# A change to a kernel

A Trainium2 kernel in Tile. Each change is traced through the code before it is run; then its result is given, and at the end why.

## The inputs

From the reference program:

~~~python
D_MODEL = 1024
BATCH = 1
SEQ = 1024
DEPTH = 2
N_MIXERS = 2
N_ATTN_LAYERS = (DEPTH + 1) // 2
N_HGRN_LAYERS = DEPTH // 2
ATT_HEADS = 16
ATT_HEAD_DIM = 64
ATT_KV_HEADS = 2
Q_LORA_RANK = 256
IDX_HEADS = 8
IDX_DIM = 128
INDEX_TOPK = 256
Q_BLOCK = 128
ATT_KV_DIM = ATT_KV_HEADS * ATT_HEAD_DIM
ATT_IN_DIM = Q_LORA_RANK + 2 * ATT_KV_DIM + IDX_DIM + IDX_HEADS
HGRN_EXPAND = 128
HGRN_HEADS = D_MODEL // HGRN_EXPAND
HGRN_F_DIM = HGRN_HEADS * HGRN_EXPAND
HGRN_V_DIM = D_MODEL // HGRN_HEADS
HGRN_CHUNK = 64
HGRN_IN_DIM = 2 * HGRN_F_DIM + D_MODEL + D_MODEL
D_FF = -(-8 * D_MODEL // (3 * 256)) * 256
ROPE_THETA = 500000.0
ATT_ROT_DIM = ATT_HEAD_DIM // 4
IDX_ROT_DIM = IDX_DIM // 4
DEEPNORM_ALPHA = (2 * DEPTH) ** 0.25
DEEPNORM_BETA = (8 * DEPTH) ** -0.25
LN_EPS = 1e-5
RMS_EPS = 1e-6
kernel_name = "dsa_hgrn2_interleaved_deepnorm"
~~~

The reference program's inputs, by name, type and shape:

~~~text
x: float32 [1, 1024, 1024]
positions: int32 [1, 1024]
att_w_in: float32 [1, 1024, 648]
att_g_cq: float32 [1, 256]
att_w_uq: float32 [1, 256, 1024]
att_w_iq: float32 [1, 256, 1024]
att_g_ik: float32 [1, 128]
att_b_ik: float32 [1, 128]
att_w_o: float32 [1, 1024, 1024]
hgrn_lb_logits: float32 [2, 1024]
hgrn_w_in: float32 [1, 1024, 4096]
hgrn_g_norm: float32 [1, 128]
hgrn_w_o: float32 [1, 1024, 1024]
ffn_w_gate: float32 [2, 1024, 2816]
ffn_w_up: float32 [2, 1024, 2816]
ffn_w_down: float32 [2, 2816, 1024]
ln_g: float32 [2, 2, 1024]
ln_b: float32 [2, 2, 1024]
~~~

## The kernel

This version passes the check below. Parts that the changes do not touch are left out, as marked.

~~~python
import math
from contextlib import ExitStack, contextmanager, nullcontext
from itertools import chain, islice
from statistics import NormalDist
import numpy as np
import concourse.bass as bass
from concourse import mybir
F32 = mybir.dt.float32
F32R = mybir.dt.float32r
BF16 = mybir.dt.bfloat16
F16 = mybir.dt.float16
I32 = mybir.dt.int32
# ... lines 13 to 16 left out
PSUM = bass.MemoryType.PSUM
P = 128
T = 1024
D = 1024
NT = T // P
KD = D // P
DFF = 2816
NFF = DFF // P
ALPHA = 4.0**0.25
# ... lines 26 to 32 left out
    rest = decimal.Decimal("0.159154943091895335768883763372514362034459645740456448747667")
    parts = []
    for _ in range(4):
        e = math.floor(math.log2(float(rest)))
        scale = decimal.Decimal(2) ** (11 - e)
# ... lines 38 to 42 left out
def at(h, n=1):
    k = 2 * (h % 4) + h // 4
    return slice(k * n, (k + 1) * n)
def weave(*steps):
    steps = [iter(x) for x in steps]
    while steps:
        steps = [x for x in steps if next(x, steps) is not steps]
class Core:
# ... lines 51 to 53 left out
        self.small, self.kd = pools["small"], pools["kd"]
        self.big = self.wa = self.gbp = None
        self.ident = ident
        self.resid = self.hold = None
        self.n = 0
    @contextmanager
    def psum(self):
        tc = self.tc
        with (
            tc.tile_pool(name=self.name("psA"), bufs=4, space=PSUM, reuse_waits="tile") as self.psA,
            tc.tile_pool(name=self.name("psB"), bufs=2, space=PSUM, reuse_waits="tile") as self.psB,
            tc.tile_pool(name=self.name("psC"), bufs=2, space=PSUM, reuse_waits="tile") as self.psC,
        ):
            yield
    def name(self, s):
        self.n += 1
        return f"{s}_{self.n}"
    def tile(self, pool, shape, dt, tag, **kw):
        return pool.tile(shape, dt, tag=tag, name=self.name(tag), **kw)
# ... lines 73 to 78 left out
    def mm3(self, out, a, b, first, last, **kw):
        mm = self.nc.tensor.matmul
        mm(out, a[0], b[0], start=first, stop=False, **kw)
        mm(out, a[0], b[1], start=False, stop=False, **kw)
        mm(out, a[1], b[0], start=False, stop=last, **kw)
    def rsqrt(self, x, n, scale, eps, tag, eng=None):
        v = eng or self.nc.vector
        h, y, t = (self.tile(self.small, [P, max(n, 4)], F32, tag + x)[:, :n] for x in "hyt")
        v.tensor_scalar(h, x, scale, eps, op0=ALU.mult, op1=ALU.add)
        v.tensor_scalar(y.bitcast(I32), h.bitcast(I32), -0.5, 1597463007.0, op0=ALU.mult, op1=ALU.add)
        for _ in range(3):
# ... lines 90 to 92 left out
        return y
    def pin(self, ins):
        return self.tc.keep_in_program_order(ins)
# ... lines 96 to 102 stand in the diff
        for i, t in enumerate(ts):
            r = self.resid[:, t, :]
            st = self.tile(self.small, [P, 2, 6], F32, "lnst")
            for c in range(2):
                v.bn_stats(st[:, c, :], r[:, c * 512 : (c + 1) * 512])
            v.bn_aggr(mv[:, i, :], st.rearrange("p a b -> p (a b)"))
            yield
        rs = self.rsqrt(mv[:, :, 1], n, 1.0, LN_EPS, "ln")
        yield
        for i, t in enumerate(ts):
# ... lines 113 to 118 stand in the diff
    def rope_load(self, wp, pos, inv):
        pt = self.tile(wp, [P, NT], I32, "pos")
        it = self.tile(wp, [P, 16], F32, "inv")
        self.nc.sync.dma_start(pt, pos)
        self.nc.sync.dma_start(it, inv.partition_broadcast(P))
        return pt, it
    def rope_tables(self, cp, wp, pt, it):
# ... lines 126 to 139 left out
        turns = self.tile(wp, [P, 7, n], F32, "q")
# ... lines 141 to 152 left out
        for i, off in enumerate((0.25, 0.0)):
# ... lines 154 to 165 left out
    def rope(self, eng, pool, tag, x, tabs):
# ... lines 167 to 174 left out
        lo, hi = (..., slice(0, h)), (..., slice(h, 2 * h))
        eng.tensor_tensor(x[lo], x[lo], tmp[hi], op=ALU.subtract)
        eng.tensor_tensor(x[hi], x[hi], tmp[lo], op=ALU.add)
    def split(self, hi, lo, x):
        self.nc.scalar.copy(hi, x)
        self.nc.vector.tensor_tensor(lo, x, hi.bitcast(F32), op=ALU.subtract)
    ORDER = (1, 5, 6, 7, 2, 3, 4)
    GROUPS = ((1, 2), (5, 6), (7, 3), (4,))
    PAIRS = ((0, 2), (1, 3), (4, 6), (5, 7))
    @contextmanager
# ... lines 185 to 198 stand in the diff
    def ps_m(self):
        return self.tile(self.ps, [P, 512], F32, self.banks[0])
# ... lines 201 to 207 stand in the diff
        if p == 0:
            x = self.xslot(g, (P, 2, m, 4, 512), F32R)
            for i, o in enumerate(self.GROUPS[g]):
                self.X[o] = x, i
        x = self.X[n][0]
        return tuple(x[:, c, :, :, p * P : (p + 1) * P] for c in range(2))
    def x_in(self, n, part, k, cols):
        x, i = self.X[n]
        return x[:, part, i, k, cols]
    def features(self, pool, p, rows, off):
# ... lines 218 to 226 left out
        four = lambda x: x.rearrange("p n (k c) -> p n k c", k=4)
        sub = lambda o, a, b: v.tensor_tensor(o, a, b, op=ALU.subtract)
        yield
        hi, lo = self.x_out(p, 1)
# ... lines 231 to 236 left out
        def put(n, x):
            hi, lo = self.x_out(p, n)
# ... lines 239 to 249 left out
        if defer:
            self.owed.append(lambda: put(4, t4))
# ... lines 252 to 258 stand in the diff
            for i, x in enumerate(terms):
# ... lines 260 to 274 stand in the diff
        self.split2([x[:, c, i, :, p * P : (p + 1) * P] for c in range(2)], y.rearrange("p (k c) -> p k c", k=4))
    def row_sums(self, rows, both, eng):
        (a1, _), (b1, b2), (s5, s6) = ((x[:, :512], x[:, 512:]) for x in (*rows, both))
        eng.tensor_tensor(s5, b1, a1, op=ALU.subtract)
        eng.tensor_tensor(s6, s5, b2, op=ALU.subtract)
# ... lines 280 to 322 stand in the diff
        for n in (1, 5, 7, 4):
            self.x_out(0, n)
        pairs = [[self.resid[:, t, :] for t in ts] for ts in self.PAIRS]
# ... lines 326 to 340 stand in the diff
        self.srcs = list(srcs)
        self.ops = {}
# ... lines 343 to 345 left out
            self.weights(n, self.ops)
            yield
# ... lines 348 to 356 stand in the diff
        hi, lo = parts
        self.nc.scalar.copy(hi, x)
        ins = (eng or self.nc.vector).tensor_tensor(lo, x, hi.bitcast(F32), op=ALU.subtract)
        if self.hold is not None:
            self.behind(ins, self.hold)
    def weights(self, n, ops):
# ... lines 363 to 372 left out
        elif n == 6:
            src = self.s2
            v.tensor_tensor(src, a11, src, op=ALU.subtract)
        elif n == 7:
            src = a21
            v.tensor_tensor(src, a21, a11, op=ALU.subtract)
# ... lines 379 to 393 stand in the diff
            dst = bank[onto or n]
            for k in range(4):
                a = tuple(cur[n][:, i, k * P : (k + 1) * P] for i in range(2))
                b = tuple(self.x_in(n, i, k, cols) for i in range(2))
                self.mm3(dst, a, b, k == 0 and onto is None, False, skip_group_check=True)
            if n == 1:
                nc.scalar.copy(u, dst)
            elif n == 6:
                add(u, u, dst)
                add(e, u, bank[5])
            elif n == 2:
                c[11] = dst
            else:
                ij = {7: 22, 3: 12, 4: 21}.get(n)
                if ij:
                    c[ij] = out(ij)
# ... lines 410 to 419 stand in the diff
    def unit(self, pool, c, tags):
        ops, more, spare = {}, len(self.raws) > 0, self.spare
        def new(tag, bufs=1):
            return self.tile(pool, [P, 512], F32, tag, bufs=bufs)
        if spare is None:
            cols = slice(0, 512)
            done = self.products(cols, c, new("u"), new("e"), lambda ij: new(*tags))
        else:
# ... lines 428 to 430 left out
            cols = slice(256, 512)
            done = self.products(cols, c, *self.half_slots(1))
# ... lines 433 to 451 left out
        for i, (wt, _) in enumerate(pairs):
# ... lines 453 to 496 left out
    def ffn_in(self, wd, more=()):
        nc, v = self.nc, self.nc.vector
        hs, wt = self.last_parts(NFF // 2)
        with self.tc.tile_pool(name=self.name("fa"), bufs=1, reuse_waits="tile") as pool:
# ... lines 501 to 526 left out
    def last(self, joint, hs, wt, wd, gb, nxt, out=None):
        nc, v = self.nc, self.nc.vector
        nq = len(hs)
        lo, hi = slice(0, 512), slice(512, 1024)
        half = range(4)
# ... lines 532 to 535 left out
        with self.tc.tile_pool(name=self.name("la"), bufs=1, reuse_waits="tile") as pool:
            def fetch(raw, n, q):
                w = {1: (0, lo), 2: (1, lo), 3: (1, hi)}.get(n)
                nc.sync.dma_start(raw[:, 0, :], hs[q][n])
# ... lines 540 to 546 stand in the diff
                if i >= len(items):
                    return
# ... lines 549 to 553 left out
                parts = [self.w_slot(n) for n in ns] or [self.tile(pool, [P, 2, 512], F32R, f"p{c}") for c in "hl"]
# ... lines 555 to 575 left out
            def products(n, banks, onto=False, stop=nq, ticks=(1, 1)):
                i0 = items.index((n, 0))
                for q in range(stop):
                    prepare(i0 + q + 2)
                    for m in half:
                        product(n, q, m, banks[m], q == 0 and not onto)
                    if n != 1 and q % 3 == 2:
                        while more and next(more[0], self) is self:
# ... lines 584 to 596 stand in the diff
            products(1, b)
            u = self.xslot(0, (P, 16, 512))
            spare = [u[:, 4 + 2 * i : 6 + 2 * i] for i in range(6)]
            if held:
                xs = [self.xslot(g, (P, 4, 2, 2, 512), F32R) for g in (1, 2)]
                more.append(hold())
# ... lines 603 to 608 left out
            wide = []
# ... lines 610 to 620 left out
            def rescale(pieces, y, wait=0):
                for _ in range(wait):
# ... lines 623 to 667 left out
            if out:
# ... lines 669 to 673 left out
                for m in half:
# ... lines 675 to 678 left out
                    p = next(p for p in (2, 3) if 4 + m in self.PAIRS[p])
                    rs, mv = self.norm_scale([stats[4 + m]])
                    self.norm_out(rows[4 + m], mv[:, 0, 0:1], rs[:, 0:1], wide, out(4 + m))
                return
            few = 2
            products(4, b, True, nq - few, ticks=pace)
# ... lines 685 to 691 stand in the diff
                        product(4, q, m - 4, b[m - 4], False)
                    add(rows[m][:, lo], b[m - 4])
                    count(m, 0)
            pairs = [[rows[m] for m in self.PAIRS[p]] for p in (2, 3)]
            half, sums = self.first_half(), []
            step = lambda x, n=1: weave(islice(x, n))
            scale, mv = self.norm_scale([stats[m] for p in (2, 3) for m in self.PAIRS[p]])
            self.hold = self.root
            for p, rs in zip((2, 3), pairs):
                for i in range(2):
                    k = 2 * (p - 2) + i
                    self.norm_row(p + 4 * i, rs[i], mv[:, k, 0:1], scale[:, k : k + 1], wide, self.root)
                sums.append(self.row_sums(rs, self.sum_slot(pool, p), self.nc.vector))
                step(first)
            step(half, 2)
# ... lines 707 to 722 left out
        self.behind(self.nc.vector.scalar_tensor_tensor(r, r, mean, wide[0], op0=ALU.subtract, op1=ALU.mult), root)
        self.nc.scalar.activation(r, r, AF.Copy, scale=scale)
# ... lines 725 to 727 left out
        v.scalar_tensor_tensor(r, r, mean, wide[0], op0=ALU.subtract, op1=ALU.mult)
# ... lines 729 to 732 left out
        scale, mv = self.norm_scale(stats[:4])
        root = self.root
        yield
        pairs = [[rows[m] for m in self.PAIRS[p]] for p in range(2)]
        sums = []
# ... lines 738 to 764 left out
    def hgrn_in(self, hs, lbl, gn, lvl):
        with self.tc.tile_pool(name="hg", bufs=1, reuse_waits="tile") as pool:
            self.hg = pool
            self.hgrn_consts(pool, lbl, gn, lvl)
            NH = 8
# ... lines 770 to 787 left out
        for n, _ in self.unit(self.hg, vg, ("vg", 3)):
# ... lines 789 to 817 left out
    def hgrn_consts(self, pool, lbl, gn, lvl):
        nc, v, gp = self.nc, self.nc.vector, self.nc.gpsimd
        NH = 8
# ... lines 821 to 844 left out
    def scores(self, h, s, qf, chunks):
        nc, v, gp, pool, lv = self.nc, self.nc.vector, self.nc.gpsimd, self.hg, self.lv
        HB = 512
        NB = HB // P
# ... lines 849 to 851 left out
        pairs = lambda x: x.rearrange("p t (n j) -> p t n j", j=2)
        chunked = lambda x, i: pairs(x.rearrange("p (t c) -> p t c", c=P)[:, 2 * i : 2 * i + 2])
        at = self.tile(pool, [P, NB, P], F32, f"at{s}")
# ... lines 855 to 872 left out
        tot, rest = f, self.tile(pool, [P, HB], F32, f"tt{s}")
        for lev in range(1, 8):
            H = 1 << (lev - 1)
# ... lines 876 to 899 left out
    def finish(self, h, vg, chunks, out):
        nc, v, gp, pool = self.nc, self.nc.vector, self.nc.gpsimd, self.hg
        HB = 512
        NB = HB // P
# ... lines 904 to 950 left out
        for s in range(2):
            on = self.tile(pool, [P, NB, P], F32, "kt")
            scale = rs[:, s * NB : (s + 1) * NB].rearrange("p (n o) -> p n o", o=1).to_broadcast([P, NB, P])
            v.tensor_tensor(on, pos[s], scale, op=ALU.mult)
            pt = self.ps_y()
            for n in range(NB):
                nc.tensor.transpose(pt[:, n * P : (n + 1) * P], on[:, n, :], self.ident)
# ... lines 958 to 980 stand in the diff
                tc.tile_pool(name="cs", bufs=1) as csp,
                tc.tile_pool(name="at", bufs=1, reuse_waits="tile") as tp,
                tc.tile_pool(name="aw", bufs=1) as ap,
                self.psum(),
            ):
                self.att_in(ap, csp, tp, x)
            rp = ctx.enter_context(tc.tile_pool(name="res", bufs=1, reuse_waits="tile"))
            self.resid = self.tile(rp, [P, NT, D], F32, "resid")
# ... lines 989 to 994 stand in the diff
                tc.tile_pool(name="psT", bufs=2, space=PSUM, reuse_waits="tile") as s.psT,
# ... lines 996 to 1002 stand in the diff
    PLAN = [(0.5, 1), (0, 0.9), (0.5, 0.9), (0.5, 0.9), (0.1, 0.7), (0, 1.1), (0, 0), (0, 0)]
    LATE = [10, 3, 3, 6, 8, 5, 13]
    def att_in(self, ap, csp, tp, x):
        nc, v, gp, s = self.nc, self.nc.vector, self.nc.gpsimd, self.att
# ... lines 1007 to 1009 left out
        def load_x(t):
            xin[t] = self.tile(tp, [P, D], F32, "xin", bufs=2)
            for c in (slice(0, 512), slice(512, D)) if t == 0 else (slice(0, D),):
# ... lines 1013 to 1015 left out
        wq, wk = [
            [tuple(self.tile(ap, [P, 1024], F32R, f"{n}{c}{k}") for c in "hl") for k in range(2)]
            for n in ("w_uq", "w_iq")
# ... lines 1019 to 1025 stand in the diff
        win = [raw(k, IN) for k in range(KD)]
        for k in range(KD):
            nc.sync.dma_start(win[k], a["w_in"][k])
        load_x(1)
        pos, inv = self.rope_load(tp, a["pos"], a["inv"])
# ... lines 1031 to 1035 left out
        def part(h, l, r):
            nc.scalar.copy(h, r)
            v.tensor_tensor(l, r, h.bitcast(F32), op=ALU.subtract)
        def feature(t):
            h = self.tile(tp, [P, KD, P], F32R, "xsh", bufs=2)
            l = self.tile(tp, [P, KD, P], F32R, "xsl", bufs=2)
            for i in range(2):
                ps = self.ps_c().rearrange("p (k c) -> p k c", k=4)
# ... lines 1044 to 1054 left out
        wide, short = self.rope_tables(csp, tp, pos, inv)
# ... lines 1056 to 1127 left out
            h, l = (self.tile(tp, [P, 2, 2, P], F32R, f"cq{x}", bufs=2) for x in "hl")
# ... lines 1129 to 1177 left out
        s.idx_ps, s.fetch = self.ps_c, gp
        s.held = {4: [], 5: []}
        s.index, s.find, s.stored = self.indexes(), self.searches(), -1
        steps = iter(self.STEPS)
        def advance():
# ... lines 1183 to 1189 stand in the diff
        S = (j + 1) * P
        return (1, S) if S <= 512 else (2, S // 2)
    def index(self, j):
        nc, v, gp, s = self.nc, self.nc.vector, self.nc.gpsimd, self.att
        bp = s.sel
        nch, n = self.chunks(j)
# ... lines 1196 to 1202 stand in the diff
        its = [] if held else [load(0)]
        for h in range(8):
            if h % 2 == 0 and h < 6 and not held:
                its.append(load(h // 2 + 1))
            w = s.wi[:, j, h : h + 1]
            for c in range(nch):
                kr = slice(c * n, (c + 1) * n)
                ps = s.idx_ps()[:, :n]
                it = tuple(x[:, h % 2, :] for x in its[h // 2]) if not held else tuple(held[h // 4][:, i, h % 4, :] for i in range(2))
# ... lines 1212 to 1236 left out
    ROUNDS = 10
# ... lines 1238 to 1240 left out
        gp, s = self.nc.gpsimd, self.att
# ... lines 1242 to 1252 left out
        gp.iota(rows, [[0, 1]], base=0, channel_multiplier=1)
        gp.tensor_scalar(s.kept, rows, 2 * self.UNIT, -(3 * TOPK + 2 * (P - 1)) * self.UNIT, op0=ALU.mult, op1=ALU.add)
    def search(self, js):
        nc, v, gp, s = self.nc, self.nc.vector, self.nc.gpsimd, self.att
        bp = s.sel
# ... lines 1258 to 1260 left out
        z = self.tile(bp, [P, T], F32, "za")
        st, mv, sd = small("sst" if js[0] < 7 else "sc5", 2, 2, 6), small("smv", 2, 2), small("ssd")
        for i, (j, sc) in enumerate(zip(js, scs)):
# ... lines 1264 to 1270 left out
        wide, half = small("wide", 1), small("half", self.ROUNDS)
        v.tensor_tensor(wide, sd[:, 0:1], sd[:, 1:2], op=ALU.max)
        v.tensor_scalar(half, s.halves[:, : self.ROUNDS], wide, None, op0=ALU.mult)
        cnt, rej, at = (small(x, bufs=2) for x in ("cnt", "rej", "at"))
# ... lines 1275 to 1290 left out
        for i, (j, sc) in enumerate(zip(js, scs)):
# ... lines 1292 to 1306 left out
        for i, sc in enumerate(scs):
# ... lines 1308 to 1312 left out
        row, whole = self.tile(bp, [1, P], F32, "row"), self.tile(bp, [1, 1], I32, "whole")
        yield
        self.pin(nc.sync.dma_start(row, bad[:, 0:1]))
        for _ in range(2):
# ... lines 1317 to 1322 left out
        with self.tc.If(gp.value_load(whole, min_val=0, max_val=2 * P) > 0):
# ... lines 1324 to 1326 left out
    def search_all(self, js, scs, z):
        gp, s = self.nc.gpsimd, self.att
        ts, tt = gp.tensor_scalar, gp.tensor_tensor
        work = self.tile(s.sel, [P, 7, 2], F32, "work")
        keys, keys2, cand, sign, word, cnt, least = (work[:, i, :] for i in range(7))
# ... lines 1332 to 1347 left out
        for bit in range(31, -1, -1):
            part, step = full[bit < 16], float(1 << bit % 16)
# ... lines 1350 to 1358 left out
        for i, (j, sc) in enumerate(zip(js, scs)):
# ... lines 1360 to 1367 left out
            while d < n:
                gp.tensor_copy(b[:, :d], a[:, :d])
                tt(b[:, d:], a[:, d:], a[:, : n - d], op=ALU.add)
                a, b, d = b, a, 2 * d
            ts(a, a, room, None, op0=ALU.is_le)
            ts(b, sc, th, None, op0=ALU.is_equal)
            tt(a, a, b, op=ALU.mult)
# ... lines 1375 to 1384 stand in the diff
            h, l = oh[k // 4][:, k % 4, :], ol[k // 4][:, k % 4, :]
            r = self.resid[:, k, :]
            nc.scalar.copy(h, r)
            v.tensor_tensor(l, r, h.bitcast(F32), op=ALU.subtract)
            wo.append((h, l))
# ... lines 1390 to 1397 stand in the diff
            gp.affine_select(diag, diag, [[-1, P]], ALU.is_ge, BIG, base=0, channel_multiplier=1)
        s.idx_ps, s.fetch = lambda: self.tile(s.psI, [P, 512], F32, "I"), nc.sync
        late, outs, norms = [], [], []
        def tick():
            for e in list(late):
# ... lines 1403 to 1406 left out
            for x in (outs, norms):
                if x and next(x[0], self) is self:
                    x.pop(0)
# ... lines 1410 to 1421 stand in the diff
                sm = self.tile(bp, [P, 8], F32, "sm", bufs=2)
                for h in range(8):
                    if j < 2:
                        if h % (4 // (j + 1)) == 0:
                            self.heads(bp, j, gi, range(h, h + 4 // (j + 1)), s.bias[j], po, sm)
                    elif j < self.WIDE:
                        self.head(bp, j, gi, h, s.bias[j], po, sm)
                    else:
                        ps.append(self.weighted(bp, j, gi, h, s.bias[j], sm))
                    if (j, gi) == (0, 1):
                        load(h)
                    if (j, gi) == (1, 0):
                        prepare(h)
# ... lines 1435 to 1441 stand in the diff
                            owed[i] -= 1
                            next(gen, None)
                    if len(ps) == 2:
                        if h % 4 == 1:
                            accs.append(self.tile(s.psO, [P, 512], F32, "O"))
                        self.mix(bp, j, gi, h // 2 % 2, ps, accs[-1])
                        ps = []
# ... lines 1449 to 1451 left out
                late.append([wait, lambda j=j, gi=gi, po=po, sm=sm, o=(oth, otl): self.heads_out(bp, j, gi, po, sm, *o)])
            if j < NT - 1:
                late.append([self.LATE[j], lambda j=j, o=(oth, otl): outs.append(self.att_out(j, o, wo))])
            while 2 <= j + 1 < NT and j + 1 not in s.done:
                next(s.index, None)
                next(s.find)
        for e in late:
            e[1]()
# ... lines 1460 to 1466 stand in the diff
        for i in range(2):
            nc.sync.dma_start(qt[64 * i : 64 * i + 64].bitcast(F32), self.att.qds[j][hh // 8, i, hh // 4 % 2])
        return qt
    WIDE = 6
    def values(self):
        s = self.att
        slots = ["sc0"] * 2 + ["sc5"] * 2 + ["za"] * 4
        wide = {x: self.tile(s.sel, [P, slots.count(x), 2, P], F32R, x) for x in dict.fromkeys(slots)}
# ... lines 1475 to 1486 left out
    def mix(self, bp, j, gi, i, ps, acc):
        nc, v, s = self.nc, self.nc.vector, self.att
        o = acc[:, i * 256 : (i + 1) * 256]
        for k0 in range(0, j + 1, 2):
            m = min(2, j + 1 - k0)
            pt = self.tile(s.psT, [P, 512], F32, "T")
            for k in range(m):
# ... lines 1494 to 1500 stand in the diff
            nc.scalar.copy(hi[:, :n], pt[:, :n])
            v.tensor_tensor(lo[:, :n], pt[:, :n], hi[:, :n].bitcast(F32), op=ALU.subtract)
            for k in range(m):
                for x in (hi, lo):
                    y = x[:, k * 256 : (k + 1) * 256]
                    first, last = k0 + k == 0 and x is hi, k0 + k == j and x is lo
                    nc.tensor.matmul(o, s.vhl[k0 + k][:, gi, :], y, start=first, stop=last)
    def both(self, i, accs):
# ... lines 1509 to 1517 left out
    def heads(self, bp, j, gi, hs, bias, po, sm):
# ... lines 1519 to 1522 left out
        ps = self.tile(s.psL, [P, 512], F32, "L").rearrange("p (h c) -> p h c", h=n)
        for i, h in enumerate(hs):
            self.fetch(bp, j, gi, h)
            for x in range(2):
                nc.tensor.matmul(ps[:, i, :], s.qt[:, h % 4, :], s.ks[gi][x][:, :S], start=x == 0, stop=x == 1)
        for i, h in enumerate(hs):
            least = self.tile(bp, [P, 1], F32, "nm", bufs=6)
            v.tensor_tensor_reduce(p[:, i, :], ps[:, i, :], bias, 1.0, 3.0e38, ALU.add, ALU.min, accum_out=least)
            nc.scalar.activation(p[:, i, :], p[:, i, :], AF.Exp, bias=least, scale=-1.0, accum_out=sm[:, at(h)])
        pt = self.tile(s.psT, [P, 512], F32, "T")
        for i in range(n):
# ... lines 1534 to 1540 stand in the diff
                c = (i * (j + 1) + k) * P
                nc.tensor.matmul(
                    po[:, at(h, 64)], pT[:, c : c + P], s.vv[:, k, gi * 64 : (gi + 1) * 64],
                    start=k == 0, stop=k == j,
                )
    def head(self, bp, j, gi, h, bias, po, sm):
        nc, v, s = self.nc, self.nc.vector, self.att
        p = self.tile(bp, [P, 1024], F32, "p", bufs=3)
        self.logits(bp, j, gi, h, bias, sm, p)
        for s0 in range(0, j + 1, 4):
            m = min(4, j + 1 - s0)
            pt = self.tile(s.psT, [P, 512], F32, "T")
# ... lines 1553 to 1559 stand in the diff
                nc.tensor.matmul(
                    po[:, at(h, 64)],
                    pT[:, i * P : (i + 1) * P],
                    s.vv[:, k, gi * 64 : (gi + 1) * 64],
# ... lines 1564 to 1573 left out
    def logits(self, bp, j, gi, h, bias, sm, p):
# ... lines 1575 to 1580 left out
        for c in range(nch):
            kr = slice(c * n, (c + 1) * n)
            ps = self.tile(s.psL, [P, 512], F32, "L")[:, :n]
            for i in range(2):
                nc.tensor.matmul(ps, s.qt[:, h % 4, :], s.ks[gi][i][:, kr], start=i == 0, stop=i == 1)
            least = self.tile(bp, [P, 1], F32, "nm", bufs=6)
            v.tensor_tensor_reduce(p[:, kr], ps, bias[:, kr], 1.0, nm, ALU.add, ALU.min, accum_out=least)
            nm = least
        nc.scalar.activation(p, p, AF.Exp, bias=nm, scale=-1.0, accum_out=sm[:, at(h)])
    def heads_out(self, bp, j, gi, po, sm, oth, otl):
# ... lines 1591 to 1597 stand in the diff
            sm.rearrange("p (h o) -> p h o", o=1).to_broadcast([P, 8, 64]),
            op=ALU.mult,
# ... lines 1600 to 1602 left out
        for i in range(4):
            nc.tensor.transpose(pt[:, i, :], of[:, i * P : (i + 1) * P], self.ident)
# ... lines 1605 to 1615 left out
    def att_last(self, o, wo):
        pw = [self.tile(self.att.psL, [P, 512], F32, "L") for _ in range(2)]
        cols = [slice(c * 512, (c + 1) * 512) for c in range(2)]
# ... lines 1619 to 1626 left out
def kernel_body(tc, x, ident, lvl, inv, pos, gcq, gik, bik, w_in, w_uq, w_iq, w_o, lbl, hw, hwo, gn,
                      wgu, wd, lng, lnb, out):
    nc = tc.nc
    with (
        tc.tile_pool(name="const", bufs=1) as cp,
        tc.tile_pool(name="small", bufs=2) as small,
        tc.tile_pool(name="kd", bufs=1, space=bass.MemoryType.DRAM) as kd,
    ):
        idt = cp.tile([P, P], F32, name="ident")
        nc.sync.dma_start(idt, ident)
        c = Core(tc, dict(small=small, kd=kd), idt)
        a = dict(pos=pos, inv=inv, gcq=gcq, gik=gik, bik=bik, w_in=w_in, w_uq=w_uq, w_iq=w_iq, w_o=w_o)
# ... lines 1639 to 1650 stand in the diff
        c.last(0, *parts, wd[0], gb[0][1], hw)
        c.hgrn_in(mixed[0], lbl, gn, lvl)
        c.banks = c.banks[::-1]
        c.last(1, *mixed, hwo, gb[1][0], wgu[1])
        parts = c.ffn_in(wd[1])
        c.last(2, *parts, wd[1], gb[1][1], None, rows)
# ... lines 1657 to 1663 left out
def _layout(inputs):
    i = {k: np.asarray(v) for k, v in inputs.items()}
    def cols(w, n):
# ... lines 1667 to 1683 left out
        ident=np.eye(P, dtype=np.float32),
# ... lines 1685 to 1698 left out
        wgu=np.concatenate([cols(i["ffn_w_gate"], P), cols(i["ffn_w_up"], P)], 3),
# ... lines 1700 to 1703 left out
def kernel(**inputs):
# ... lines 1705 to 1712 left out
    for name in _ARGS:
        a = _np.ascontiguousarray(laid[name])
        arrays[f"in_{name}_dram"] = a
        args.append(nc.dram_tensor(f"in_{name}_dram", a.shape, _mybir.dt.from_np(a.dtype), kind="ExternalInput").ap())
    for i, (shape, dtype) in enumerate(_OUTS):
        dt = _mybir.dt.from_np(_np.dtype(dtype))
        args.append(nc.dram_tensor(f"out_{i}_dram", shape, dt, kind="ExternalOutput").ap())
# ... lines 1720 to 1725 left out
~~~

## The check

Each version is built for the chip and then run in the instruction-level simulator with its race detector on. The run must end, and the outputs must be finite and agree with the reference within bounds. A version can fail by a data race, a semaphore race, a deadlock, NaN or inf, wrong values, a read of memory that it has not written, or a refusal by the build. The simulator fills memory that was never written with NaN and refuses most reads of bytes that still belong to an earlier tile. Tile gives a tile its slot at its first write; tiles of one tag take their slots in the order in which the code first writes them, while other ready work may be reordered; a deadlock over slots is found when the kernel is built. The race detector takes semaphore waits and drains, with what follows from them, as order. Queue order serves between TensorE's matmuls and transposes, except in the row-tile case below; on another engine it does not order a compute instruction's write after an earlier compute instruction's read, whatever the distance. It also counts as data races, when nothing orders them, two engines on one PSUM bank and 32-partition quadrant, reads included; two matmuls from different row tiles of one tiling mode into one bank and quadrant; and two Pool instructions in which different Q7 cores both read or both write the same 16 partitions, the cores being counted from each operand's start partition. A wait on an engine's compute instruction covers its earlier compute instructions. Most reads of SBUF or PSUM bytes last written under another tensor's name are refused, padding included.

## Change 1, to the kernel above

~~~diff
--- before.py
+++ after.py
@@ -96,7 +96,7 @@
     def behind(self, ins, other):
         info = mybir.DependencyInfo(mybir.DependencyClass.NoSync, mybir.DependencyReason.DATA)
         self.tc.add_manual_dep(ins.ins, other.ins.name, info, reason="order")
-    def layer_norm(self, ts, g):
+    def layer_norm(self, ts, g, b):
         nc, v = self.nc, self.nc.vector
         n = len(ts)
         mv = self.tile(self.small, [P, 4, 2], F32, "lnmv")[:, :n]
@@ -113,6 +113,8 @@
             r = self.resid[:, t, :]
             v.scalar_tensor_tensor(r, r, mv[:, i, 0:1], g, op0=ALU.subtract, op1=ALU.mult)
             nc.scalar.activation(r, r, AF.Copy, scale=rs[:, i : i + 1])
+            for c in (slice(0, 512), slice(512, D)):
+                nc.gpsimd.tensor_tensor(r[:, c], r[:, c], b[:, c], op=ALU.add)
             yield
     def row(self):
         return self.tile(self.gbp, [P, D], F32, "gb", bufs=2)
@@ -185,14 +187,20 @@
     def dense(self):
         tc = self.tc
         self.ops, self.raws, self.srcs = {}, [], []
+        right = lambda name: tc.tile_pool(name=name, bufs=1, side="right", reuse_waits="tile")
         with (
-            tc.tile_pool(name="wp", bufs=1, side="right", reuse_waits="tile") as self.wp,
-            tc.tile_pool(name="xp", bufs=1, side="right", reuse_waits="tile") as self.xp,
+            right("w") as self.wp,
+            right("x0") as x0,
+            right("ra") as ra,
+            right("x1") as x1,
+            right("x2") as x2,
+            right("rb") as self.rb,
+            right("x3") as x3,
             tc.tile_pool(name="sd", bufs=2, side="right") as self.small,
             tc.tile_pool(name="ps", bufs=4, space=PSUM, reuse_waits="tile") as self.ps,
             tc.tile_pool(name="dr", bufs=1, space=bass.MemoryType.DRAM) as self.dr,
         ):
-            self.X, self.owed, self.spare = {}, [], None
+            self.X, self.owed, self.spare, self.xp, self.turns, self.rp = {}, [], None, (x0, x1, x2, x3), 0, (self.rb, ra)
             self.banks = ("M", "Y")
             self.rd = [None] * NT
             yield
@@ -201,7 +209,7 @@
     def ps_y(self):
         return self.tile(self.ps, [P, 512], F32, self.banks[1])
     def xslot(self, g, shape, dt=F32):
-        return self.tile(self.xp, list(shape), dt, f"x{g}")
+        return self.tile(self.xp[g], list(shape), dt, f"x{g}")
     def x_out(self, p, n):
         g = next(i for i, x in enumerate(self.GROUPS) if n in x)
         m = len(self.GROUPS[g])
@@ -252,7 +260,7 @@
         else:
             put(4, t4)
         yield
-    def turn(self, y, terms, off=None, sign=1):
+    def turn(self, y, terms, off=None):
         mm = self.nc.tensor.matmul
         for k in range(4):
             c = slice(k * P, (k + 1) * P)
@@ -260,15 +268,14 @@
                 flags = dict(is_transpose=True, start=k + i == 0, stop=True, skip_group_check=True)
                 mm(y[:, c], x[:, c], self.ident, **flags)
         if off is not None:
-            mm(y, off, self.blocks if sign > 0 else self.minus, start=False, stop=True, skip_group_check=True)
+            mm(y, off, self.blocks, start=False, stop=True, skip_group_check=True)
     def operand(self, p, n, rows, both, off=None):
         self.operand_out(p, n, self.operand_sum(n, rows, both, off))
     def operand_sum(self, n, rows, both, off):
         (a1, a2), (b1, b2), (s5, s6) = ((x[:, :512], x[:, 512:]) for x in (*rows, both))
         terms = {1: (a1,), 2: (a2,), 3: (b2,), 5: (s5,), 6: (s6,), 7: (s6, a1), 4: (a2, s6)}[n]
         y = self.ps_y()
-        part = None if off is None or n in (4, 5) else off[:, {1: 0, 7: 2}.get(n, 1), :]
-        self.turn(y, terms, part, -1 if n in (6, 7) else 1)
+        self.turn(y, terms, None if off is None or n in (4, 5) else off[:, {1: 0, 7: 2, 6: 3}.get(n, 1), :])
         return y
     def operand_out(self, p, n, y):
         x, i = self.X[n]
@@ -280,43 +287,39 @@
         return both
     def kits(self, pool, work, bs):
         nc, gp = self.nc, self.nc.gpsimd
-        self.signs = self.tile(self.kd, [12, 2, 512], BF16, "signs")
+        self.select = self.tile(self.kd, [12, 512], BF16, "select")
         self.kit = {}
-        at, both = work[0:4, 0:4].rearrange("p (k o) -> p k o", o=1), work[0:4, 512:1024].bitcast(BF16)
-        for i, x in enumerate((1.0, -1.0)):
-            y = both[:, i * 512 : (i + 1) * 512]
-            ones = self.ident[0:4, 0:4].rearrange("p (k o) -> p k o", o=1).to_broadcast([4, 4, P])
-            gp.tensor_scalar(y.rearrange("p (k c) -> p k c", k=4), ones, x, None, op0=ALU.mult)
+        y = work[0:4, 0:256].bitcast(BF16)
+        ones = self.ident[0:4, 0:4].rearrange("p (k o) -> p k o", o=1).to_broadcast([4, 4, P])
+        gp.tensor_copy(y.rearrange("p (k c) -> p k c", k=4), ones)
         for j in range(3):
-            gp.dma_start(self.signs[4 * j : 4 * j + 4].rearrange("k i c -> k (i c)"), both)
-        yield
-        rest, part = work[0:4, 0:384], work[0:4, 384:960].bitcast(BF16)
-        both = rest.rearrange("k (i c) -> k i c", i=3)
+            gp.dma_start(self.select[4 * j : 4 * j + 4], y)
+        yield
+        rest, part = work[0:4, 0:512], work[0:4, 512:1024].bitcast(BF16)
+        four = rest.rearrange("k (i c) -> k i c", i=4)
         for b, name, scale in bs:
-            o = self.kit[name] = self.tile(self.kd, [12, 384], BF16, self.name(name[0]))
-            gp.dma_start(both[:, 0:2, :], b.rearrange("(i k c) -> k i c", i=2, k=4))
+            o = self.kit[name] = self.tile(self.kd, [12, 512], BF16, self.name(name[0]))
+            gp.dma_start(four[:, 0:2, :], b.rearrange("(i k c) -> k i c", i=2, k=4))
             yield
             if scale is not None:
-                gp.tensor_scalar(both[:, 0:2, :], both[:, 0:2, :], scale, None, op0=ALU.mult)
-            gp.tensor_tensor(both[:, 2, :], both[:, 1, :], both[:, 0, :], op=ALU.subtract)
+                gp.tensor_scalar(four[:, 0:2, :], four[:, 0:2, :], scale, None, op0=ALU.mult)
+            gp.tensor_tensor(four[:, 2, :], four[:, 0, :], four[:, 1, :], op=ALU.subtract)
+            gp.tensor_scalar(four[:, 3, :], four[:, 1, :], -1.0, None, op0=ALU.mult)
             for j in range(3):
-                x = part[:, j * 384 : (j + 1) * 384]
+                x = part[:, j % 2 * 512 : (j % 2 + 1) * 512]
                 gp.tensor_copy(x, rest)
                 gp.dma_start(o[4 * j : 4 * j + 4], x)
                 yield
                 if j < 2:
                     gp.tensor_tensor(rest, rest, x, op=ALU.subtract)
     def picks(self, pool):
-        x = self.tile(pool, [12, 2, 512], BF16, "signs")
-        self.nc.sync.dma_start(x.rearrange("p i c -> p (i c)"), self.signs.rearrange("p i c -> p (i c)"))
-        self.blocks, self.minus = x[:, 0, :], x[:, 1, :]
+        self.blocks = self.tile(pool, [12, 512], BF16, "blocks")
+        self.nc.sync.dma_start(self.blocks, self.select)
     def parts(self, pool, name):
-        o = self.tile(pool, [12, 3, P], BF16, name[0])
+        o = self.tile(pool, [12, 4, P], BF16, name[0])
         self.nc.sync.dma_start(o.rearrange("p i c -> p (i c)"), self.kit[name])
         return o
-    def enter(self, srcs, pool):
-        self.picks(pool)
-        off = self.parts(pool, "off0")
+    def enter(self, srcs):
         first, half = self.begin(srcs), self.first_half()
         step = lambda x, n=1: weave(islice(x, n))
         step(first, 4)
@@ -326,15 +329,11 @@
         for p, rs in enumerate(pairs):
             for i, r in enumerate(rs):
                 self.keep(p + 4 * i, r)
-        free = [self.row() for _ in range(2)][::-1]
         for ps in ((0, 1), (2, 3)):
-            sums = []
-            for p in ps:
-                slot = self.tile(pool, [P, D], F32, "both") if p % 2 else free[p // 2]
-                sums.append(self.row_sums(pairs[p], slot, self.nc.vector if p > 1 else self.nc.gpsimd))
+            sums = [self.row_sums(pairs[p], self.row(), self.nc.vector) for p in ps if p > 1] or self.early
             for n in self.ORDER:
                 for p in ps:
-                    self.operand(p, n, pairs[p], sums[p % 2], off)
+                    self.operand(p, n, pairs[p], sums[p % 2])
                 step(half)
                 step(first)
     def begin(self, srcs):
@@ -348,9 +347,12 @@
         self.raws.pop(0)
         self.load_unit()
         yield
+    def raw(self):
+        self.turns += 1
+        return self.tile(self.rp[self.turns % 2], [P, 2, 2, 512], F32, "raw")
     def load_unit(self):
         if self.srcs:
-            w = self.tile(self.wp, [P, 2, 2, 512], F32, "raw", bufs=2)
+            w = self.raw()
             self.nc.sync.dma_start(w.rearrange("p a b c -> p (a b c)"), self.srcs.pop(0))
             self.raws.append(w)
     def split2(self, parts, x, eng=None):
@@ -379,15 +381,15 @@
         ops[n] = self.w_slot(n)
         self.split2((ops[n][:, 0, :], ops[n][:, 1, :]), src)
     def w_slot(self, n):
-        return self.tile(self.wp, [P, 2, 512], F32R, f"w{n}")
-    def products(self, cols, c, u, e, out):
+        return self.tile(self.rb if n == 2 else self.wp, [P, 2, 512], F32R, f"w{n}")
+    def products(self, cols, c, u, e, out, order=ORDER):
         nc, v = self.nc, self.nc.vector
         cur, bank = self.ops, {}
         def add(o, a, b):
             ins = v.tensor_tensor(o, a, b, op=ALU.add)
             if self.hold is not None:
                 self.behind(ins, self.hold)
-        for n in self.ORDER:
+        for n in order:
             onto = {2: 1, 3: 5, 4: 7}.get(n)
             if onto is None:
                 bank[n] = self.ps_m()[:, : cols.stop - cols.start]
@@ -410,10 +412,10 @@
                     add(c[ij], e if n == 7 else u, dst)
             yield n
     def first_half(self):
-        x = self.tile(self.wp, [P, 2, 2, 512], F32, "raw", bufs=2)
+        x = self.raw()
         self.spare = x.rearrange("p a b (c n) -> p (a b c) n", c=2)
         self.half = {}
-        yield from self.products(slice(0, 256), self.half, *self.half_slots(0))
+        yield from self.products(slice(0, 256), self.half, *self.half_slots(0), (1, 5, 6, 7, 4, 2, 3))
     def half_slots(self, i):
         x = self.spare
         return x[:, 0, :], x[:, 1, :], lambda ij: x[:, 2 + 3 * i + (22, 12, 21).index(ij), :]
@@ -540,7 +542,7 @@
                 nc.sync.dma_start(raw[:, 1, :], wd[2 * q + w[0]][:, w[1]] if w else wt[q][n])
             def load(i):
                 if i == 0 or (len(items) - i) % 2 == 0:
-                    self.two = self.tile(self.wp, [P, 2, 2, 512], F32, "raw", bufs=2)
+                    self.two = self.raw()
                 raws[i] = self.two[:, (len(items) - i) % 2]
                 fetch(raws[i], *items[i])
             def prepare(i):
@@ -584,13 +586,14 @@
                             more.pop(0)
                     tick(ticks[q % 2])
             def offset(dst, i):
-                for k in range(4):
+                for k in range(4) if joint else ():
                     c = slice(k * P, (k + 1) * P)
                     nc.tensor.matmul(
                         dst[:, c], self.blocks[:, c], plus[:, i, :], start=False, stop=True, skip_group_check=True
                     )
             self.picks(pool)
-            plus, off = self.parts(pool, f"plus{joint}"), self.parts(pool, f"off{joint + 1}") if nxt else None
+            plus = self.parts(pool, f"plus{joint}") if joint else None
+            off = self.parts(pool, f"off{joint + 1}") if nxt else None
             for i in range(2):
                 prepare(i)
             b = [self.ps_y() for _ in half]
@@ -685,7 +688,7 @@
             while jobs:
                 tick()
             first = self.begin(nxt)
-            weave(islice(first, 4))
+            weave(islice(first, 6))
             for p in (2, 3):
                 for m in self.PAIRS[p]:
                     for q in range(nq - few, nq):
@@ -958,23 +961,25 @@
             gs = gates[s]
             v.scalar_tensor_tensor(out[s], pt, self.gnc, gs, op0=ALU.mult, op1=ALU.mult)
             yield
-    def attention(self, ctx, a, x, g, bs):
+    def attention(self, ctx, a, x, g, b, bs):
         nc, tc, v = self.nc, self.tc, self.nc.vector
         NH, IH = 16, 8
         with (
+            tc.tile_pool(name="sel", bufs=1, side="right") as sel,
             tc.tile_pool(name="kv", bufs=1, side="right") as kvp,
             tc.tile_pool(name="qd", bufs=1, space=bass.MemoryType.DRAM) as qd,
         ):
             s = self.att = type("Att", (), {})()
             s.a = a
-            s.sc, s.done, s.kits, s.bs = {}, set(), iter(()), bs
-            s.kih = self.tile(kvp, [P, T], F32R, "kih")
-            s.kil = self.tile(kvp, [P, T], F32R, "kil")
+            s.sc, s.done, s.bs = {}, set(), bs
             s.ks = [[self.tile(kvp, [P, T], F32R, f"ks{i}{j}") for j in range(2)] for i in range(2)]
             s.vv = self.tile(kvp, [P, NT, P], F32, "vv")
             s.wi = self.tile(kvp, [P, NT, IH], F32, "wi")
             s.bias = [self.tile(kvp, [P, (j + 1) * P], BF16, f"bias{j}") for j in reversed(range(NT))][::-1]
-            s.sel = kvp
+            s.long = ctx.enter_context(tc.tile_pool(name="long", bufs=1, reuse_waits="tile"))
+            s.kih = self.tile(s.long, [P, T], F32R, "kih")
+            s.kil = self.tile(s.long, [P, T], F32R, "kil")
+            s.sel, s.keys = sel, kvp
             s.qds = [self.tile(qd, [2, 2, 2, 64, 4, P], F32, f"qd{t}") for t in range(NT)]
             s.ids = [self.tile(qd, [P, 4, 2, 2, P], F32, f"id{t}") for t in range(NT)]
             with (
@@ -989,6 +994,9 @@
             self.gbp = ctx.enter_context(tc.tile_pool(name="gb", bufs=1, reuse_waits="tile"))
             with (
                 tc.tile_pool(name="wo", bufs=1, reuse_waits="tile") as self.big,
+                tc.tile_pool(name="ot", bufs=1, reuse_waits="tile") as s.ot,
+                tc.tile_pool(name="wl", bufs=1, reuse_waits="tile") as s.wl,
+                tc.tile_pool(name="bu", bufs=1, reuse_waits="tile") as s.bu,
                 tc.tile_pool(name="bt", bufs=1, reuse_waits="tile") as bp,
                 tc.tile_pool(name="psL", bufs=2, space=PSUM, reuse_waits="tile") as s.psL,
                 tc.tile_pool(name="psI", bufs=1, space=PSUM, reuse_waits="tile") as s.psI,
@@ -996,7 +1004,7 @@
                 tc.tile_pool(name="psO", bufs=2, space=PSUM, reuse_waits="tile") as s.psO,
                 tc.tile_pool(name="psW", bufs=1, space=PSUM, reuse_waits="tile") as s.psW,
             ):
-                self.att_main(bp, x, g)
+                self.att_main(bp, x, g, b)
     ORDER_IN = """p0 f2 p1 f3 k0 w p2 f4 p3 f5 k1 p4 f6 q2 p5 f7 q3 s2 p6 s3 k2 a q0 a p7 s0 a q1 a
         q4 s1 a k3 q5 s4 a a s5 a q6 a a q7 s6 a a s7 a a"""
     STEPS = [4, 4, 4, 4, 0, 4, 4, 4, 5, 4, 5, 5, 5, 5]
@@ -1019,7 +1027,7 @@
         ]
         wh = self.tile(ap, [P, KD, IN], F32R, "winh")
         wl = self.tile(ap, [P, KD, IN], F32R, "winl")
-        slots = [(tp, "qx", 2)] * 2 + [(s.sel, f"sc{i}", 1) for i in (3, 2, 1, 0)]
+        slots = [(tp, "qx", 2)] * 2 + [(s.sel, f"sc{i}", 1) for i in (3, 0, 1, 2)]
         def raw(i, n):
             pool, tag, bufs = slots[i % len(slots)]
             return self.tile(pool, [P, n], F32, tag, bufs=bufs)
@@ -1183,7 +1191,9 @@
             for _ in range(next(steps)):
                 next(s.index, None)
         does = dict(p=project, f=feature, k=keys, q=query, s=store, w=lambda _: query_weights(), a=lambda _: advance())
+        kits = self.kits(ap, self.tile(s.sel, [P, T], F32, "za"), s.bs)
         for step in self.ORDER_IN.split():
+            next(kits, None)
             does[step[0]](int(step[1:] or 0))
     @staticmethod
     def chunks(j):
@@ -1196,7 +1206,7 @@
         S = nch * n
         sc = self.tile(bp, [P, S], F32, f"sc{j % 4 if j >= 4 else j + 2}")
         def load(k):
-            it = self.tile(bp, [P, 2, 2, P], F32R, "it", bufs=2)
+            it = self.tile(s.keys, [P, 2, 2, P], F32R, "it", bufs=2)
             s.fetch.dma_start(it.bitcast(F32), s.ids[j][:, k])
             return it[:, 0], it[:, 1]
         held = s.held.pop(j, None)
@@ -1375,10 +1385,11 @@
             ts(b, sc, th, None, op0=ALU.is_gt)
             tt(a, a, b, op=ALU.add)
             ts(s.bias[j], a, -BIG, BIG, op0=ALU.mult, op1=ALU.add)
-    def att_main(self, bp, x, g):
+    def att_main(self, bp, x, g, b):
         nc, v, gp, s = self.nc, self.nc.vector, self.nc.gpsimd, self.att
-        wo, gain = [], self.row()
-        oh, ol = [[self.tile(self.big, [P, 4, T], F32R, f"{n}{i}") for i in range(2)] for n in ("xh", "xl")]
+        wo, wide = [], [self.row() for _ in range(2)]
+        w = {n: self.tile(s.wl if n == "xl0" else self.big, [P, 4, T], F32R, n) for n in ("xh0", "xh1", "xl1", "xl0")}
+        oh, ol = [[w[f"{n}{i}"] for i in range(2)] for n in ("xh", "xl")]
         def load(k):
             nc.sync.dma_start(self.resid[:, k, :], s.a["w_o"][k])
         def prepare(k):
@@ -1390,8 +1401,8 @@
         def rows(k):
             gp.dma_start(self.resid[:, k, :], x[k * P : (k + 1) * P, :])
             if k == KD - 1:
-                nc.sync.dma_start(gain, g.partition_broadcast(P))
-                s.kits = self.kits(self.gbp, self.row(), s.bs)
+                for d, y in zip(wide, (g, b)):
+                    nc.sync.dma_start(d, y.partition_broadcast(P))
         for j in (0, 1):
             gp.memset(s.bias[j], 0.0)
             diag = s.bias[j][:, j * P :]
@@ -1410,12 +1421,12 @@
         owed = [0.0, 0.0]
         s.ahead = self.queries(bp, 0, 0)
         for j in range(NT):
-            oth = self.tile(bp, [P, KD, P], F32R, "oth")
-            otl = self.tile(bp, [P, KD, P], F32R, "otl")
+            oth = self.tile(s.ot, [P, KD, P], F32R, "oth")
+            otl = self.tile(s.ot, [P, KD, P], F32R, "otl")
             if j == self.WIDE:
                 self.values()
             if j >= NT - 2:
-                norms.append(self.layer_norm(((0, 1, 2, 3), (4, 5))[j - NT + 2], gain))
+                norms.append(self.layer_norm(((0, 1, 2, 3), (4, 5))[j - NT + 2], *wide))
             for gi in range(2):
                 po = None if j >= self.WIDE else self.tile(s.psO, [P, 512], F32, "O")
                 ps, accs = [], []
@@ -1435,7 +1446,11 @@
                     if (j, gi) == (1, 1):
                         rows(h)
                     tick()
-                    next(s.kits, None)
+                    if (j, gi, h) == (NT - 1, 0, 6):
+                        self.early = [
+                            self.row_sums([self.resid[:, t, :] for t in self.PAIRS[p]], self.tile(s.long, [P, D], F32, f"ki{x}"), gp)
+                            for p, x in enumerate("hl")
+                        ]
                     for i, gen in enumerate((s.index, s.find)):
                         owed[i] += self.PLAN[j][i]
                         while owed[i] >= 1:
@@ -1460,7 +1475,7 @@
         for x in outs + norms:
             weave(x)
         self.att_last((oth, otl), wo)
-        weave(self.layer_norm((6, 7), gain))
+        weave(self.layer_norm((6, 7), *wide))
     def queries(self, bp, j, hh):
         nc = self.nc
         qt = self.tile(bp, [P, 4, P], F32R, "qt", bufs=2)
@@ -1494,7 +1509,7 @@
                 for e in range(2):
                     c = (k0 + k) * P
                     nc.tensor.transpose(pt[:, (2 * k + e) * P : (2 * k + e + 1) * P], ps[e][:, c : c + P], self.ident)
-            hi = self.tile(bp, [P, 512], F32R, "pT", bufs=3)
+            hi = self.tile(s.bu, [P, 512], F32R, "pT", bufs=3)
             tag, bufs = (("rel", 2), ("sc1", 1))[k0 // 2 % 2]
             lo = self.tile(s.sel, [P, 512], F32R, tag, bufs=bufs)
             n = m * 256
@@ -1534,7 +1549,7 @@
             for k in range(j + 1):
                 c = (i * (j + 1) + k) * P
                 nc.tensor.transpose(pt[:, c : c + P], p[:, i, k * P : (k + 1) * P], self.ident)
-        pT = self.tile(bp, [P, 512], F32, "pT", bufs=3)
+        pT = self.tile(s.bu, [P, 512], F32, "pT", bufs=3)
         nc.scalar.copy(pT, pt)
         for i, h in enumerate(hs):
             for k in range(j + 1):
@@ -1553,7 +1568,7 @@
             for i in range(m):
                 c = (s0 + i) * P
                 nc.tensor.transpose(pt[:, i * P : (i + 1) * P], p[:, c : c + P], self.ident)
-            pT = self.tile(bp, [P, 512], F32, "pT", bufs=3)
+            pT = self.tile(s.bu, [P, 512], F32, "pT", bufs=3)
             nc.scalar.copy(pT[:, : m * P], pt[:, : m * P])
             for i in range(m):
                 k = s0 + i
@@ -1591,7 +1606,7 @@
         nc, v, s = self.nc, self.nc.vector, self.att
         po, pool, tag = (po, s.psO, "O") if j < self.WIDE else (s.po, s.psI, "I")
         v.reciprocal(sm, sm)
-        o = self.tile(bp, [P, 8, 64], F32, "qr", bufs=2)
+        o = self.tile(s.bu, [P, 8, 64], F32, "qr", bufs=2)
         v.tensor_tensor(
             o,
             po.rearrange("p (h d) -> p h d", h=8),
@@ -1639,12 +1654,11 @@
         gb = [[(lng[i, j], lnb[i, j]) for j in range(2)] for i in range(2)]
         with ExitStack() as ctx:
             bs = [x[1] for y in gb for x in y]
-            bs = [(bs[0], "off0", None)] + [x for i in range(3) for x in ((bs[i], f"plus{i}", ALPHA), (bs[i + 1], f"off{i + 1}", None))]
-            c.attention(ctx, a, x, gb[0][0][0], bs[:-1])
+            bs = [x for i in (1, 2) for x in ((bs[i], f"off{i}", None), (bs[i], f"plus{i}", ALPHA))]
+            c.attention(ctx, a, x, *gb[0][0], bs)
             dense = c.dense()
             dense.__enter__()
-            with tc.tile_pool(name="ng", bufs=1, reuse_waits="tile") as ng:
-                c.enter(wgu[0], ng)
+            c.enter(wgu[0])
         rows = lambda m: out[(0, 1, 4, 5, 2, 3, 6, 7)[m] * P :][:P, :]
         mixed = c.last_parts(KD // 2)
         parts = c.ffn_in(wd[0], [(mixed[1][q], hwo[2 * q : 2 * q + 2]) for q in range(KD // 2)])
~~~

### Trace

1. The hunks in order.
- `layer_norm` takes `b` and adds it to `resid` rows on GpSimd, in two halves.
- `dense` splits `wp`/`xp` into right-side pools w, x0, ra, x1, x2, rb, x3. `xslot` picks `self.xp[g]`.
- `turn` loses its sign; `operand_sum` picks part 3 for n = 6.
- `kits`, `picks` and `parts` use one `select` table and four parts per bias.
- `enter` drops its pool and offset and uses `self.early`.
- `raw()` alternates ra and rb, tag "raw". `w_slot(2)` moves to rb.
- `products` takes an `order`; `first_half` passes `(1, 5, 6, 7, 4, 2, 3)`.
- `last` takes 6 steps of `begin`, and skips `plus` for joint 0.
- `attention` adds pools sel, long, ot, wl and bu; kih and kil go to long. `kits` runs in `att_in` on tag "za". `self.early` is formed at (7, 0, 6).

2. Does the new add in `layer_norm` read legal, written bytes? `r` is SBUF fp32, last written by the ScalarE scale. `b` is the second entry of `wide`, loaded by `for d, y in zip(wide, (g, b))` at k == KD - 1. Both operands are SBUF, so GpSimd may take them. The order from ScalarE to GpSimd goes through tracked tiles. The norms start at j = 6, after the load at (1, 1). Closed.

3. Are the bias values still right? Formerly part 2 was b1 - b0, used with sign -1 for n = 7, which gives b0 - b1. Now `four[:, 2]` = `four[:, 0] - four[:, 1]`, the same. For n = 6 it was -b1, and `four[:, 3]` is -b1. The first norm's bias is now in the rows themselves, so `enter` needs no offset and joint 0 no `plus`. The list holds off1, plus1, off2, plus2: joint 0 asks for off1, joint 1 for plus1 and off2, joint 2 for plus2. All names exist.

4. Does `kits` finish, and do its slices fit? It yields once, then 4 times for each of 4 biases: 17 yields. ORDER_IN has more than 30 tokens with one `next(kits, None)` each, so it ends. `y` is 256 fp32 words, 512 bf16. `rest` is words 0 to 511, `part` words 512 to 1023, 1024 bf16. `j % 2 * 512` gives 0, 512, 0, so j = 2 rewrites the slice that the DMA of j = 0 reads; that is a tracked write after a read on one tile. The [12, 512] shape matches `parts`' [12, 4, P]. Nothing wrong here.

5. Is `self.early` formed from finished rows and in a free slot? Norm (0, 1, 2, 3) has 4 + 1 + 4 = 9 yields and is appended at j = 6, which has 16 ticks, so it ends before (7, 0, 6). PAIRS[0] = (0, 2) and PAIRS[1] = (1, 3) lie in it. Tags kih and kil are last read by index(7), which has run to its end before j = 6. The new tiles are 4 KiB each, as the old ones were. Pool long stays open until `ctx` closes, after `enter`. The access holds.

6. Space in `enter`: w 6 x 4 KiB = 24 and tag "s" 2, ra 8, rb 12, x0 to x2 96, x3 16, so 158 KiB on the right. Left: ident 0.5, long 8, res 32, gb 8, so 48.5. The sum 206.5 KiB is 211456 bytes, against about 208 KiB, leaving about 1,400 bytes for small and sd. Their printed tags are tens of bytes each (lnst 48, lnmv 32, h/y/t 16), doubled; the other tags are in left-out lines. The dropped `ng` took about 6.75 KiB, so growth is about 1.25 KiB. Some risk, no failure shown.

7. Does `raw()` deadlock? Turn 1 goes to ra (first unit), turn 2 to rb (`first_half`'s spare), turn 3 to ra after the weights are read. Two slots in strict alternation; no printed line makes an earlier release depend on a later raw tile. In `last`, taking 6 steps of `begin` claims w6 and w7 before the tail `product(4, q, ...)`. If those hold the tail's parts, their release waits only for matmuls that `prepare` has already fed: `prepare(i0 + q + 2)` up to q = nq - 3 covers the last item. Not a cycle on the printed lines.

8. Is the new order (1, 5, 6, 7, 4, 2, 3) numerically fine within `products`? n = 4 accumulates onto bank 7 after `add(c[22], e, dst)` has read it, and n = 2 and n = 3 go onto banks 1 and 5. u is final after n = 6 and e is formed there. The arithmetic stands, given that the operands exist.

9. Do the operands exist when `enter` drives it? `products` reads `b = tuple(self.x_in(n, i, k, cols) for i in range(2))` with cols 0:256, that is p = 0 and 1. The loop for ps = (0, 1) does `self.operand(p, n, pairs[p], sums[p % 2])` in `self.ORDER` = (1, 5, 6, 7, 2, 3, 4), then `step(half)`, which advances `half` by one product.
- Trip 0: operand 1 is written, half runs n = 1.
- Trips 1, 2, 3: operands 5, 6, 7, half runs 5, 6, 7.
- Trip 4: operand 2 is written, half runs its fifth entry, n = 4.
- Trip 5: operand 3, half runs 2.
- Trip 6: operand 4 is written, half runs 3.

So the matmuls of n = 4 are issued in trip 4, two trips before `operand_out(p, 4, ...)` writes the tile.

10. Could another line have filled X[4] earlier? `for n in (1, 5, 7, 4): self.x_out(0, n)` only makes the tile through `xslot` and returns views; nothing is written there. The only write in `enter` is `operand_out`, through `split2`. x3 holds group `(4,)` alone, so no other operand writes it. `self.ops[4]` is not the gap: four steps of `first`, then one a trip, likely give weight 4 before trip 4 (the head of `begin`'s loop is left out). In the old order n = 4 was seventh and met trip 6, just after its write. The dependency is built in program order, so the later write does not precede the read; it becomes a write after it.

11. Weighing. The read of the x3 tile by the n = 4 matmuls before any write under its name is certain on every schedule. Space in `enter` is only a possibility. The bytes have either no slot yet or hold NaN or an earlier attention tile's data, so the expected stop is a refused read of unwritten memory; a builder's refusal of a tile without a slot would be the next likeliest form.

Verdict before the run: it reads memory that it has not written, or goes out of bounds (chance of passing: 5 in 100).

### Result

The version read memory that it had not written, or went out of bounds.

~~~text
RuntimeError: Attempt to read data for sbuf tensor x3_1620_10381 (id: 1014) accessed memory that's potentially conflicting with
  - xh0_448_2237 (line 72, 
~~~

## Trying a fix

Steps 9 and 10 found it: x3_1620_10381 is the x3 tile of operand 4, read before its first write, while its bytes still belong to xh0_448_2237; the message is cut there. The cure tried here is that `first_half` follows `ORDER`, which `enter` writes by and which earlier suited `last` too.

~~~diff
--- before.py
+++ after.py
@@ -416,5 +416,5 @@
         self.spare = x.rearrange("p a b (c n) -> p (a b c) n", c=2)
         self.half = {}
-        yield from self.products(slice(0, 256), self.half, *self.half_slots(0), (1, 5, 6, 7, 4, 2, 3))
+        yield from self.products(slice(0, 256), self.half, *self.half_slots(0))
     def half_slots(self, i):
         x = self.spare
~~~

With the default `ORDER`, trips 4, 5 and 6 of `enter` write operands 2, 3 and 4 just before `half` reads each, and the weights come earlier still. No tile or byte is added. `last` gets back the product order that passed before. What remains is what the first fault may have hidden: the about 1,400 bytes left in step 6, and the raw slots when `last` takes six steps of `begin`. Chance of passing: 77 in 100.

The patched version passed the check.

The pass confirms that the read came from the order in `first_half`; the patched version was not run on a chip. The patch cures the fault but gives up the new order in `last` too, leaving the `order` argument of `products` unused. Writing operands in the new order in `enter` is another place, untested. "the weights come earlier still" guesses at the left-out head of `begin`'s loop. The first fault could not have hidden a lack of space or a deadlock over slots: the simulator refused the read, and it runs only after the build.

## Why change 1 failed

The rule, from the check's statement, is that most reads of bytes still owned by an earlier tile are refused; making a tile and its views writes nothing. Before the change `first_half` followed `ORDER`, so product 4 came after its operand in `enter`.

A chip would be harmed too (not run): by the code's order the product multiplies leftover bytes, and the later write cannot mend it.

The trace in hindsight. The forecast before the first run was right. Step 9 decided it, running `enter`'s loop by hand against the order passed by `first_half`, and step 10 closed the escape through `x_out`. The result settles step 11's choice between forms: the bytes held an earlier attention tile, and the simulator refused the read. The first run reached the simulator, so its build had already answered step 6's space doubt and step 7's doubt of a deadlock over slots; the pass answers them for the patched version. Steps 6 and 7 rested partly on left-out lines, as did step 10's weights.

To carry over. When a consumer generator's order is changed, run it beside each caller that interleaves it with a producer, trip by trip, and check that every operand is written before its product; an order that suits one caller can break another.
